# Window and context attention: handing transposed probabilities over per key block, and reordering the softmax scaling on the vector engine

A Trainium2 kernel in raw Bass, reviewed for correctness before it was run.

## The reference

~~~python
import jax
import jax.numpy as jnp
from jax import lax
import numpy as np
D_MODEL = 1024
BATCH = 1
SEQ = 256
DEPTH = 2
CTX_LEN = 256
GRID_W = 64
N_MOD = 9
NORM_EPS = 1e-6
D_FF = 2816
ATTN_HEADS = 8
ATTN_KV_HEADS = 2
ATTN_GROUP = ATTN_HEADS // ATTN_KV_HEADS
ATTN_HEAD_DIM = 128
WINDOW = 128
ATTN_BLOCK = 128
ROPE_THETA = 10000.0
GLA_HEADS = 4
GLA_KEY_DIM = 128
GLA_VALUE_DIM = 256
GLA_GATE_RANK = 16
GLA_GATE_TEMP = 16.0
GLA_CHUNK = 64
ATTN_Q_W = ATTN_HEADS * ATTN_HEAD_DIM
ATTN_KV_W = ATTN_KV_HEADS * ATTN_HEAD_DIM
GLA_K_W = GLA_HEADS * GLA_KEY_DIM
GLA_V_W = GLA_HEADS * GLA_VALUE_DIM
CTX_SIDE_COLS = (ATTN_KV_W, ATTN_KV_W, GLA_K_W, GLA_V_W, GLA_GATE_RANK, GLA_GATE_RANK)
QUERY_SIDE_COLS = (ATTN_Q_W, GLA_K_W, GLA_V_W, D_MODEL, D_MODEL)
N_CTX_SIDE = sum(CTX_SIDE_COLS)
IN_COLS = N_CTX_SIDE + sum(QUERY_SIDE_COLS)
kernel_name = 'hybrid_flow_backbone_block'
def split_cols(z, sizes):
    idx = [int(i) for i in np.cumsum(sizes)[:-1]]
    return jnp.split(z, idx, axis=-1)
def flip_time(t):
    return jnp.flip(t, axis=1)
def rmsnorm(x, w):
    x32 = x.astype(jnp.float32)
    y = x32 * lax.rsqrt(jnp.mean(x32 * x32, axis=-1, keepdims=True) + NORM_EPS)
    return (y * w.astype(jnp.float32)).astype(x.dtype)
def adaln(cond, w, b):
    m = (cond @ w + b)[..., None, :]
    return jnp.split(m, N_MOD, axis=-1)
def modulate(h, shift, scale):
    return h * (1 + scale) + shift
def swiglu(h, w13, w2):
    up, gate = jnp.split(h @ w13, 2, axis=-1)
    return (jax.nn.silu(gate) * up) @ w2
def axial_rope_tables(n_tokens):
    rows = n_tokens // GRID_W
    row = jnp.repeat(jnp.arange(rows), GRID_W).astype(jnp.float32)
    col = jnp.tile(jnp.arange(GRID_W), rows).astype(jnp.float32)
    half = ATTN_HEAD_DIM // 2
    inv_freq = ROPE_THETA ** (-jnp.arange(0, half, 2, dtype=jnp.float32) / half)
    ang_r = row[:, None] * inv_freq[None, :]
    ang_c = col[:, None] * inv_freq[None, :]
    return (jnp.cos(ang_r), jnp.sin(ang_r), jnp.cos(ang_c), jnp.sin(ang_c))
def rotate_pairs(x, cos, sin):
    x1, x2 = jnp.split(x.astype(jnp.float32), 2, axis=-1)
    cos = cos[:, None, :]
    sin = sin[:, None, :]
    return jnp.concatenate([x1 * cos - x2 * sin, x1 * sin + x2 * cos], axis=-1)
def axial_rope(x, tabs):
    cos_r, sin_r, cos_c, sin_c = tabs
    x_row, x_col = jnp.split(x, 2, axis=-1)
    return jnp.concatenate([rotate_pairs(x_row, cos_r, sin_r), rotate_pairs(x_col, cos_c, sin_c)], axis=-1).astype(x.dtype)
def window_attention(q, k, v, kc, vc, sink):
    B, S = q.shape[:2]
    L = kc.shape[1]
    nb = S // ATTN_BLOCK
    scale = ATTN_HEAD_DIM ** -0.5
    qb = q.reshape(B, nb, ATTN_BLOCK, ATTN_KV_HEADS, ATTN_GROUP, ATTN_HEAD_DIM)
    def band(t):
        tp = jnp.pad(t, ((0, 0), (ATTN_BLOCK, ATTN_BLOCK), (0, 0), (0, 0)))
        tp = tp.reshape(B, nb + 2, ATTN_BLOCK, ATTN_KV_HEADS, ATTN_HEAD_DIM)
        return jnp.concatenate([tp[:, :-2], tp[:, 1:-1], tp[:, 2:]], axis=2)
    kw, vw = band(k), band(v)
    qi = jnp.arange(ATTN_BLOCK)[:, None]
    kj = jnp.arange(3 * ATTN_BLOCK)[None, :] - ATTN_BLOCK
    key_pos = jnp.arange(nb)[:, None, None] * ATTN_BLOCK + kj[None]
    mask = (jnp.abs(kj - qi) <= WINDOW)[None] & (key_pos >= 0) & (key_pos < S)
    s_win = jnp.einsum('bnqhgd,bnkhd->bnhgqk', qb, kw).astype(jnp.float32) * scale
    s_win = jnp.where(mask[None, :, None, None], s_win, -jnp.inf)
    s_ctx = jnp.einsum('bnqhgd,blhd->bnhgql', qb, kc).astype(jnp.float32) * scale
    s_sink = jnp.broadcast_to(sink.reshape(ATTN_KV_HEADS, ATTN_GROUP, 1, 1).astype(jnp.float32), s_ctx.shape[:-1] + (1,))
    p = jax.nn.softmax(jnp.concatenate([s_win, s_ctx, s_sink], axis=-1), axis=-1).astype(v.dtype)
    p_win = p[..., :3 * ATTN_BLOCK]
    p_ctx = p[..., 3 * ATTN_BLOCK:3 * ATTN_BLOCK + L]
    o = jnp.einsum('bnhgqk,bnkhd->bnqhgd', p_win, vw) + jnp.einsum('bnhgql,blhd->bnqhgd', p_ctx, vc)
    return o.reshape(B, S, ATTN_Q_W)
def context_attention(qc, kc, vc, sink):
    B, L = qc.shape[:2]
    scale = ATTN_HEAD_DIM ** -0.5
    qg = qc.reshape(B, L, ATTN_KV_HEADS, ATTN_GROUP, ATTN_HEAD_DIM)
    s = jnp.einsum('blhgd,bmhd->bhglm', qg, kc).astype(jnp.float32) * scale
    s_sink = jnp.broadcast_to(sink.reshape(ATTN_KV_HEADS, ATTN_GROUP, 1, 1).astype(jnp.float32), s.shape[:-1] + (1,))
    p = jax.nn.softmax(jnp.concatenate([s, s_sink], axis=-1), axis=-1).astype(vc.dtype)
    o = jnp.einsum('bhglm,bmhd->blhgd', p[..., :L], vc)
    return o.reshape(B, L, ATTN_Q_W)
def gla_log_decay(lowrank, w, b):
    B, T = lowrank.shape[:2]
    logit = (lowrank @ w + b).astype(jnp.float32)
    return (jax.nn.log_sigmoid(logit) / GLA_GATE_TEMP).reshape(B, T, GLA_HEADS, GLA_KEY_DIM)
def gla_chunk_scan(q, k, v, g, s0):
    B, T, H, dk = q.shape
    dv = v.shape[-1]
    nc = T // GLA_CHUNK
    out_dtype = v.dtype
    def chunks(t):
        return jnp.moveaxis(t.astype(jnp.float32).reshape(B, nc, GLA_CHUNK, H, t.shape[-1]), 1, 0)
    causal = jnp.tril(jnp.ones((GLA_CHUNK, GLA_CHUNK), dtype=bool))
    def step(s, inp):
        qc, kc, vc, gc = inp
        b = jnp.cumsum(gc, axis=1)
        o_inter = jnp.einsum('bchd,bhde->bche', qc * jnp.exp(b), s)
        diff = b[:, :, None] - b[:, None, :]
        decay = jnp.exp(jnp.where(causal[None, :, :, None, None], diff, -jnp.inf))
        a = jnp.einsum('bijhd,bjhd->bhij', qc[:, :, None] * decay, kc)
        o_intra = jnp.einsum('bhij,bjhe->bihe', a, vc)
        b_last = b[:, -1]
        s_new = jnp.exp(b_last)[..., None] * s + jnp.einsum('bchd,bche->bhde', kc * jnp.exp(b_last[:, None] - b), vc)
        return s_new, o_inter + o_intra
    s_final, o = lax.scan(step, s0.astype(jnp.float32), (chunks(q), chunks(k), chunks(v), chunks(g)))
    o = jnp.moveaxis(o, 0, 1).reshape(B, T, H, dv).astype(out_dtype)
    return o, s_final
def gla_final_state(k, v, g):
    k = k.astype(jnp.float32)
    v = v.astype(jnp.float32)
    b = jnp.cumsum(g.astype(jnp.float32), axis=1)
    w = jnp.exp(b[:, -1:] - b)
    return jnp.einsum('bthd,bthe->bhde', k * w, v)
def gla_output(o, r, w):
    B, T = r.shape[:2]
    return rmsnorm(o, w).reshape(B, T, GLA_V_W) * jax.nn.silu(r)
def merge_branches(y_attn, y_gla, gate_a, gate_g, w_ba, w_bg, w_out):
    return (jax.nn.sigmoid(gate_a) * (y_attn @ w_ba) + jax.nn.sigmoid(gate_g) * (y_gla @ w_bg)) @ w_out
def mixer(h, hc, w_in, q_norm_w, k_norm_w, sink, gw_f, gb_f, gw_b, gb_b, gla_norm_w, w_ba, w_bg, w_out, tabs, need_ctx_out):
    B, S, _ = h.shape
    L = hc.shape[1]
    ak, av, gk, gv, glr_f, glr_b, aq, gq, gr, gate_a, gate_g = split_cols(h @ w_in, CTX_SIDE_COLS + QUERY_SIDE_COLS)
    akc, avc, gkc, gvc, glrc_f, glrc_b = split_cols(hc @ w_in[:, :N_CTX_SIDE], CTX_SIDE_COLS)
    q = axial_rope(rmsnorm(aq.reshape(B, S, ATTN_HEADS, ATTN_HEAD_DIM), q_norm_w), tabs)
    k = axial_rope(rmsnorm(ak.reshape(B, S, ATTN_KV_HEADS, ATTN_HEAD_DIM), k_norm_w), tabs)
    v = av.reshape(B, S, ATTN_KV_HEADS, ATTN_HEAD_DIM)
    kc = rmsnorm(akc.reshape(B, L, ATTN_KV_HEADS, ATTN_HEAD_DIM), k_norm_w)
    vc = avc.reshape(B, L, ATTN_KV_HEADS, ATTN_HEAD_DIM)
    y_attn = window_attention(q, k, v, kc, vc, sink)
    gla_scale = GLA_KEY_DIM ** -0.5
    qg = gq.reshape(B, S, GLA_HEADS, GLA_KEY_DIM) * gla_scale
    kg = gk.reshape(B, S, GLA_HEADS, GLA_KEY_DIM)
    vg = gv.reshape(B, S, GLA_HEADS, GLA_VALUE_DIM)
    g_f = gla_log_decay(glr_f, gw_f, gb_f)
    g_b = gla_log_decay(glr_b, gw_b, gb_b)
    kgc = gkc.reshape(B, L, GLA_HEADS, GLA_KEY_DIM)
    vgc = gvc.reshape(B, L, GLA_HEADS, GLA_VALUE_DIM)
    gc_f = gla_log_decay(glrc_f, gw_f, gb_f)
    gc_b = gla_log_decay(glrc_b, gw_b, gb_b)
    if need_ctx_out:
        aqc, gqc, grc, gate_ac, gate_gc = split_cols(hc @ w_in[:, N_CTX_SIDE:], QUERY_SIDE_COLS)
        qc = rmsnorm(aqc.reshape(B, L, ATTN_HEADS, ATTN_HEAD_DIM), q_norm_w)
        yc_attn = context_attention(qc, kc, vc, sink)
        qgc = gqc.reshape(B, L, GLA_HEADS, GLA_KEY_DIM) * gla_scale
        zero = jnp.zeros((B, GLA_HEADS, GLA_KEY_DIM, GLA_VALUE_DIM), jnp.float32)
        oc_f, s_f = gla_chunk_scan(qgc, kgc, vgc, gc_f, zero)
        oc_b, s_b = gla_chunk_scan(flip_time(qgc), flip_time(kgc), flip_time(vgc), flip_time(gc_b), zero)
        yc_gla = gla_output(oc_f + flip_time(oc_b), grc, gla_norm_w)
        yc = merge_branches(yc_attn, yc_gla, gate_ac, gate_gc, w_ba, w_bg, w_out)
    else:
        s_f = gla_final_state(kgc, vgc, gc_f)
        s_b = gla_final_state(flip_time(kgc), flip_time(vgc), flip_time(gc_b))
        yc = None
    o_f, _ = gla_chunk_scan(qg, kg, vg, g_f, s_f)
    o_b, _ = gla_chunk_scan(flip_time(qg), flip_time(kg), flip_time(vg), flip_time(g_b), s_b)
    y_gla = gla_output(o_f + flip_time(o_b), gr, gla_norm_w)
    y = merge_branches(y_attn, y_gla, gate_a, gate_g, w_ba, w_bg, w_out)
    return y, yc
def setup_inputs(seed: int = 0) -> dict:
    key = jax.random.key(seed)
    ks = jax.random.split(key, 24)
    f32 = jnp.float32
    def nrm(k, shape, scale):
        return jax.random.normal(k, shape, f32) * scale
    return {
        'x': nrm(ks[0], (BATCH, SEQ, D_MODEL), 1.0),
        'c': nrm(ks[1], (BATCH, D_MODEL), 1.0),
        'ctx': nrm(ks[2], (BATCH, CTX_LEN, D_MODEL), 1.0),
        'c_ctx': nrm(ks[3], (D_MODEL,), 1.0),
        'w_mod': nrm(ks[4], (DEPTH, D_MODEL, N_MOD * D_MODEL), 0.5 * D_MODEL ** -0.5),
        'b_mod': nrm(ks[5], (DEPTH, N_MOD * D_MODEL), 0.02),
        'norm_w': 1.0 + nrm(ks[6], (DEPTH, 3, D_MODEL), 0.02),
        'ffn1_w13': nrm(ks[7], (DEPTH, D_MODEL, 2 * D_FF), D_MODEL ** -0.5),
        'ffn1_w2': nrm(ks[8], (DEPTH, D_FF, D_MODEL), D_FF ** -0.5),
        'ffn2_w13': nrm(ks[9], (DEPTH, D_MODEL, 2 * D_FF), D_MODEL ** -0.5),
        'ffn2_w2': nrm(ks[10], (DEPTH, D_FF, D_MODEL), D_FF ** -0.5),
        'w_in': nrm(ks[11], (DEPTH, D_MODEL, IN_COLS), D_MODEL ** -0.5),
        'q_norm_w': 1.0 + nrm(ks[12], (DEPTH, ATTN_HEAD_DIM), 0.02),
        'k_norm_w': 1.0 + nrm(ks[13], (DEPTH, ATTN_HEAD_DIM), 0.02),
        'attn_sink': nrm(ks[14], (DEPTH, ATTN_HEADS), 0.5),
        'gla_gate_w_fwd': nrm(ks[15], (DEPTH, GLA_GATE_RANK, GLA_K_W), GLA_GATE_RANK ** -0.5),
        'gla_gate_b_fwd': nrm(ks[16], (DEPTH, GLA_K_W), 0.1),
        'gla_gate_w_bwd': nrm(ks[17], (DEPTH, GLA_GATE_RANK, GLA_K_W), GLA_GATE_RANK ** -0.5),
        'gla_gate_b_bwd': nrm(ks[18], (DEPTH, GLA_K_W), 0.1),
        'gla_norm_w': 1.0 + nrm(ks[19], (DEPTH, GLA_VALUE_DIM), 0.02),
        'w_branch_attn': nrm(ks[20], (DEPTH, ATTN_Q_W, D_MODEL), ATTN_Q_W ** -0.5),
        'w_branch_gla': nrm(ks[21], (DEPTH, GLA_V_W, D_MODEL), GLA_V_W ** -0.5),
        'w_out': nrm(ks[22], (DEPTH, D_MODEL, D_MODEL), D_MODEL ** -0.5),
    }
def reference(x, c, ctx, c_ctx, w_mod, b_mod, norm_w, ffn1_w13, ffn1_w2, ffn2_w13, ffn2_w2, w_in, q_norm_w, k_norm_w, attn_sink, gla_gate_w_fwd, gla_gate_b_fwd, gla_gate_w_bwd, gla_gate_b_bwd, gla_norm_w, w_branch_attn, w_branch_gla, w_out):
    tabs = axial_rope_tables(x.shape[1])
    cond = jax.nn.silu(c)
    cond_ctx = jax.nn.silu(c_ctx)
    xc = ctx
    for l in range(DEPTH):
        last = l == DEPTH - 1
        m = adaln(cond, w_mod[l], b_mod[l])
        mc = adaln(cond_ctx, w_mod[l], b_mod[l])
        x = x + 0.5 * m[2] * swiglu(modulate(rmsnorm(x, norm_w[l, 0]), m[0], m[1]), ffn1_w13[l], ffn1_w2[l])
        xc = xc + 0.5 * mc[2] * swiglu(modulate(rmsnorm(xc, norm_w[l, 0]), mc[0], mc[1]), ffn1_w13[l], ffn1_w2[l])
        h = modulate(rmsnorm(x, norm_w[l, 1]), m[3], m[4])
        hc = modulate(rmsnorm(xc, norm_w[l, 1]), mc[3], mc[4])
        y, yc = mixer(h, hc, w_in[l], q_norm_w[l], k_norm_w[l], attn_sink[l],
                      gla_gate_w_fwd[l], gla_gate_b_fwd[l], gla_gate_w_bwd[l], gla_gate_b_bwd[l],
                      gla_norm_w[l], w_branch_attn[l], w_branch_gla[l], w_out[l], tabs, not last)
        x = x + m[5] * y
        x = x + 0.5 * m[8] * swiglu(modulate(rmsnorm(x, norm_w[l, 2]), m[6], m[7]), ffn2_w13[l], ffn2_w2[l])
        if not last:
            xc = xc + mc[5] * yc
            xc = xc + 0.5 * mc[8] * swiglu(modulate(rmsnorm(xc, norm_w[l, 2]), mc[6], mc[7]), ffn2_w13[l], ffn2_w2[l])
    return x
_drawn_inputs = setup_inputs
def setup_inputs(seed=0):
    import zlib
    import numpy as np
    out = dict(_drawn_inputs(seed))
    spreads = {}
    factors = {'norm_w': 6.308,
     'q_norm_w': 8.0,
     'k_norm_w': 8.0,
     'attn_sink': 8.0,
     'gla_gate_w_fwd': 2.927,
     'gla_gate_b_fwd': 8.0,
     'gla_gate_w_bwd': 2.771,
     'gla_gate_b_bwd': 8.0,
     'gla_norm_w': 8.0}
    for name, (base, spread) in spreads.items():
        noise = np.random.default_rng([zlib.crc32(name.encode()), seed]).standard_normal(out[name].shape)
        drawn = base * np.exp(spread * noise) if base else spread * noise
        out[name] = jnp.asarray(drawn.astype(out[name].dtype))
    for name, factor in factors.items():
        out[name] = (out[name] * factor).astype(out[name].dtype)
    return out
~~~

## The kernel before

This version passed the check below.

Parts that the change does not touch are left out, as marked.

~~~python
from contextlib import ExitStack
import numpy as np
import concourse.bass as bass
import concourse.mybir as mybir
F32 = mybir.dt.float32
F32R = mybir.dt.float32r
U8 = mybir.dt.uint8
ALU = mybir.AluOpType
ACT = mybir.ActivationFunctionType
AX = mybir.AxisListType
P = 128
D = 1024
LN_EXP = "natural_log_exp_and_others"
KT = D // P
S = 256
T2 = 2 * S
NTB = T2 // P
DEPTH = 2
N_MOD = 9
EPS = 1e-6
D_FF = 2816
FT = D_FF // P
GROUPS = FT // 2
HEADS = 8
KVH = 2
GRP = HEADS // KVH
SCALE = P ** -0.5
GH = 4
DV = 256
RANK = 16
TEMP = 16.0
UW = 256
UN = KT * UW
COL = dict(ak=0, av=256, gk=512, gv=1024, lr=2048, aq=2080, gq=3104, gr=3616, ga=4640, gg=5664)
LEVELS = [64, 32, 16, 8, 4, 2, 1]
MOD_UNITS = N_MOD * D // UW
MOD_FIRST = 8
PAIR_AT = 2
MOD_GROUP = 4
FFN_SEGMENTS = [[(3, 4), (8, 2)], [(11, 2)], [(7, 2), (4, 0)], [(11, 0)]]
# ... lines 41 to 61 left out
START = schedule()
N_UNITS = START["end"]
def hybrid_backbone(nc, a, out):
    ctx = ExitStack()
    with ctx:
        def sb(name, shape, dt=F32, stack=ctx):
            return stack.enter_context(nc.sbuf_tensor(name, shape, dt))
        def sem(name):
            return ctx.enter_context(nc.semaphore(name))
        PS = ctx.enter_context(nc.psum_tensor("PS", [P, 8, 512], F32))
# ... lines 72 to 75 left out
        WH = sb("WH", [P, 2, UN], F32R)
        WL = sb("WL", [P, 2, UN], F32R)
# ... lines 78 to 81 left out
        Q_NORM, K_NORM, BIAS_F, BIAS_B, GLA_NORM = 0, 2, 4, 12, 20
# ... lines 83 to 112 left out
        with ExitStack() as r:
# ... lines 114 to 127 left out
            with ExitStack() as r2:
# ... lines 129 to 132 left out
                with ExitStack() as r3:
# ... lines 134 to 139 left out
                    A = sb("A", [P, T2], stack=r3)
# ... lines 141 to 208 left out
        at_prob = sem("at_prob")
        at_t = sem("at_t")
        at_pth = sem("at_pth")
        at_ptl = sem("at_ptl")
        at_out = sem("at_out")
        at_yh = sem("at_yh")
# ... lines 215 to 247 left out
        yg_f = sem("yg_f")
        yg_hi = sem("yg_hi")
        yg_ready = sem("yg_ready")
        out_t = sem("out_t")
        out_ready = sem("out_ready")
        wmod_d = [a["w_mod"][l].rearrange("(k p) c -> p k c", p=P) for l in range(DEPTH)]
        win_d = [a["w_in"][l].rearrange("(k p) c -> p k c", p=P) for l in range(DEPTH)]
        w13_d = [a[w][l].rearrange("(k p) c -> p k c", p=P) for l in range(DEPTH) for w in ("ffn1_w13", "ffn2_w13")]
        w2_d = [a[w][l].rearrange("(k p) c -> p k c", p=P) for l in range(DEPTH) for w in ("ffn1_w2", "ffn2_w2")]
        wba_d = [a["w_branch_attn"][l].rearrange("(k p) c -> p k c", p=P) for l in range(DEPTH)]
        wbg_d = [a["w_branch_gla"][l].rearrange("(k p) c -> p k c", p=P) for l in range(DEPTH)]
        wout_d = [a["w_out"][l].rearrange("(k p) c -> p k c", p=P) for l in range(DEPTH)]
        def half(t, par, e, rows):
            if rows:
                return t[:, par, e * UN // 2:(e + 1) * UN // 2]
            return t[:, par, :].rearrange("p (k e c) -> p e k c", k=KT, e=2)[:, e]
        def tokens(k):
            return T2 if k < 3 else S
        def ffn_norm(k):
            return 3 * (k // 2) + 2 * (k % 2)
        def qtokens(l):
            return T2 if l == 0 else S
        SETS = [[(kv, qb) for kv in range(KVH) for qb in range(qtokens(l) // P)] for l in range(DEPTH)]
        set0 = [0, len(SETS[0])]
        tile0 = 10
        def keys(qb):
            return (0, NTB) if qb < 2 else (S, 2)
        def nbase(name):
            return START[name]
        GROUPS0, MODQ0, groups, q0 = {}, {}, MOD_FIRST // MOD_GROUP, MOD_FIRST
        for k in range(2 * DEPTH):
            for s, (iters, fill) in enumerate(FFN_SEGMENTS[k]):
                GROUPS0[(k, s)], MODQ0[(k, s)] = groups, q0
                groups += iters if fill else 0
                q0 += iters * fill
        GROUPS0["end"] = groups
        MODS_FOR_NORM = [GROUPS0[(0, 0)], GROUPS0[(1, 0)], GROUPS0[(1, 0)], GROUPS0[(2, 0)], groups, groups]
        MODS_FOR_GATE = [GROUPS0[(1, 0)]] + MODS_FOR_NORM[1:]
        FIRST_PAIRS = {START[("ffn_in", k, s)]: GROUPS * k + sum(it for it, _ in FFN_SEGMENTS[k][:s]) + 1
                       for k in range(2 * DEPTH) for s, (_, fill) in enumerate(FFN_SEGMENTS[k]) if fill == 0}
        block = ctx.enter_context(nc.Block())
        @block.sync
        def _(sp):
            sp.dma_start(rows[0:16, 2, :], a["cond_rows"]).then_inc(rows_in, 16)
            sp.dma_start(ident[:], a["c_ident"]).then_inc(ident_in, 16)
            sp.dma_start(rows[0:72, 0, :], a["b_mod"][0].rearrange("(r p) -> r p", p=P)).then_inc(rows_in, 16)
            sp.dma_start(rows[0:72, 1, :], a["b_mod"][1].rearrange("(r p) -> r p", p=P)).then_inc(rows_in, 16)
            sp.dma_start(rows[0:48, 3, :], a["norm_w"].rearrange("l j (r p) -> (l j r) p", p=P)).then_inc(rows_in, 16)
            for at, name in ((Q_NORM, "q_norm_w"), (K_NORM, "k_norm_w"), (BIAS_F, "gla_gate_b_fwd"),
                             (BIAS_B, "gla_gate_b_bwd"), (GLA_NORM, "gla_norm_w")):
                src = a[name].rearrange("l (r p) -> (l r) p", p=P)
                sp.dma_start(rows[64 + at:64 + at + src.shape[0], 3, :], src).then_inc(rows_in, 16)
            def load(n, slot, view, shape, pair=0):
                if pair == 0 and not (isinstance(n, int) and n < 2):
                    sp.wait_ge(lo_ready, 2 * n - 2)
                if pair == 1:
# ... lines 304 to 329 left out
            for k in range(4):
                l = k // 2
                if k % 2 == 1:
                    n = START[("attn_proj", l)]
                    cols = [COL["av"], COL["ak"]] + [COL["aq"] + j * UW for j in range(4)]
                    for j, c in enumerate(cols):
                        load(n + j, (n + j) % 2, win_d[l][:, :, c:c + UW], KT)
                    n = START[("branch_a", l)]
# ... lines 338 to 343 left out
                    for pr in range(2):
                        cols += [COL["gk"] + pr * UW, COL["gq"] + pr * UW]
                        for h in (2 * pr, 2 * pr + 1):
                            cols += [COL["gv"] + h * UW, COL["gr"] + h * UW]
                    for j, c in enumerate(cols):
                        load(n + j, (n + j) % 2, win_d[l][:, :, c:c + UW], KT)
                    n = START[("branch_g", l)]
# ... lines 351 to 357 left out
                g0 = 0
                for s, (iters, fill) in enumerate(FFN_SEGMENTS[k]):
                    n, per = START[("ffn_in", k, s)], 2 + fill
                    with sp.Fori(0, iters) as i:
# ... lines 362 to 377 left out
        def _(pool):
# ... lines 379 to 386 left out
            def diffs(l, q):
                T = qtokens(l)
# ... lines 389 to 395 left out
                for v, m in enumerate(LEVELS):
# ... lines 397 to 408 left out
                    nc.gpsimd.tensor_tensor(ov[:, 1, :, 1, :], bv[:, 0, :, 1, :], fm, ALU.subtract)
                    nc.gpsimd.tensor_tensor(ov[:, 1, :, 0, :], bv[:, 1, :, 0, :], bm, ALU.subtract).then_inc(lv_diff, 1)
            for l in range(DEPTH):
                norm(3 * l, T2)
# ... lines 413 to 417 left out
        def _(act):
            def prep(n, par, rows=False, gate=None):
# ... lines 420 to 428 left out
                for e in range(2):
                    nc.scalar.copy(half(WH, par, e, rows), half(raw, par, e, rows)).then_inc(hi_ready, 1)
            act.wait_ge(vec_t, 3)
            nc.scalar.activation(condT[:], PS[:, 7, 0:16].rearrange("p (c k) -> p c k", c=2), ACT.Silu).then_inc(cond_silu, 1)
            act.wait_ge(cond_silu, 1)
            nc.scalar.copy(cst[:, :, 0:2].rearrange("p k c -> p c k"), condT[:]).then_inc(cst_hi, 1)
            prep(0, 0, rows=True)
            act.wait_ge(eps_ready, 1)
# ... lines 437 to 439 left out
            def ffn_start(n):
                k = 2 * (n // 3) + (n % 3) // 2
                return START[("ffn_in", k, 0)], k, FFN_SEGMENTS[k][0][1] if n % 3 != 1 else 0
            def first_mods(n):
                u, k, fill = ffn_start(n)
# ... lines 445 to 450 left out
            def norm(n, T, width=D):
# ... lines 452 to 455 left out
                act.wait_ge(ss_done, n + 1)
                nc.scalar.activation(rstd[:, 0:T], PS[:, 0, 0:T], ACT.Ln, bias=epsc[:, 0:1], scale=1.0 / width).then_inc(ln_done, 1)
                act.wait_ge(ln_done, n + 1)
                nc.scalar.activation(rstd[:, 0:T], rstd[:, 0:T], ACT.Exp, scale=-0.5).then_inc(rstd_done, 1)
                first_mods(n)
                for kt in range(KT):
                    if kt == PAIR_AT:
                        first_pair(n)
                    act.wait_ge(hf_done, KT * n + kt + 1)
                    nc.scalar.copy(hH[:, kt, 0:T], sq[:, kt, 0:T]).then_inc(h_hi, 1)
            def ffn(k):
                T, g0 = tokens(k), GROUPS * k
                done = 0
                nc.scalar.preload_act_table(ACT.Silu)
                for s, (iters, fill) in enumerate(FFN_SEGMENTS[k]):
                    n, per = START[("ffn_in", k, s)], 2 + fill
                    gb = g0 + done
# ... lines 473 to 483 left out
                    def hidden(i):
                        act.wait_ge(half_done, 2 * (n + per * (i + 1)))
                        nc.scalar.activation(sg[:, 1, 0:T], PS[:, 1, 0:T], ACT.Silu).then_inc(silu_done, 1)
                        act.wait_ge(gated_b, gb + i + 1)
                        nc.scalar.copy(hidH[:, bass.ds(2 * (i + done), 2), 0:T], sg[:, :, 0:T]).then_inc(hid_hi, 1)
                    if s:
                        first_preps(0)
# ... lines 491 to 502 left out
            def qk_tiles(l, j):
                return [(tile0 * l + 2 * (j - 1) + e, T2 if j == 1 else qtokens(l)) for e in range(2)]
            def attn_proj(l):
                n = START[("attn_proj", l)]
                prep(n + 1, (n + 1) % 2)
                act.wait_ge(half_done, 2 * (n + 1))
                nc.scalar.copy(vH[:], PS[:, 0:2, :].rearrange("p a (b c) -> p (a b) c", c=UW)).then_inc(v_hi, 1)
                def squares(j):
                    act.wait_ge(half_done, 2 * (n + j + 1))
                    for e, (t, T) in enumerate(qk_tiles(l, j)):
                        if t >= 2:
                            act.wait_ge(qk_ss, t - 1)
                        nc.scalar.activation(qsq[:, e, 0:T], PS[:, 2 * (j % 3) + e, 0:T], ACT.Square).then_inc(qk_sq, 1)
                def rsq(j):
                    for e, (t, T) in enumerate(qk_tiles(l, j)):
                        act.wait_ge(qk_ss, t + 1)
                        if t >= 2:
                            act.wait_ge(qk_n, t - 1)
                        nc.scalar.activation(qrs[:, e, 0:T], PS[:, 6 + e, 0:T], ACT.Ln, bias=epsc[:, 0:1], scale=1.0 / P).then_inc(qk_ln, 1)
                    for e, (t, T) in enumerate(qk_tiles(l, j)):
                        act.wait_ge(qk_ln, t + 1)
                        nc.scalar.activation(qrs[:, e, 0:T], qrs[:, e, 0:T], ACT.Exp, scale=-0.5).then_inc(qk_rs, 1)
                def split(j):
                    for e, (t, T) in enumerate(qk_tiles(l, j)):
                        act.wait_ge(qk_rot, t + 1)
                        dst = kH[:, e, 0:T] if j == 1 else actH[:, 2 * (j - 2) + e, 0:T]
                        nc.scalar.copy(dst, qn[:, e, 0:T]).then_inc(qk_hi, 1)
                for j in range(1, 8):
                    if j < 6:
                        prep(n + j + 1, (n + j + 1) % 2)
                        squares(j)
                    if 1 <= j - 1 < 6:
                        rsq(j - 1)
                    if 1 <= j - 2 < 6:
                        split(j - 2)
            def attention(l):
                A0, sets = set0[l], SETS[l]
                def exps(i):
                    kv, qb = sets[i]
                    k0, nkb = keys(qb)
                    act.wait_ge(at_nm, A0 + i + 1)
                    if A0 + i:
                        act.wait_ge(at_t, A0 + i)
                    for g in range(GRP):
                        nc.scalar.activation(prob[:, g, 0:nkb * P], PS[:, g, 0:nkb * P], ACT.Exp, bias=small[:, 8 + g:9 + g],
                                             scale=SCALE, accum_out=small[:, 16 + g:17 + g])
                    nc.scalar.activation(small[:, 24:28], small[:, 12:16], ACT.Exp).then_inc(at_exp, 1)
                exps(0)
                for i, (kv, qb) in enumerate(sets):
                    k0, nkb = keys(qb)
                    act.wait_ge(at_t, A0 + i + 1)
                    nc.scalar.copy(ptH[:, 0:nkb, :], PS[:, 4:4 + nkb, :]).then_inc(at_pth, 1)
                    if i + 1 < len(sets):
                        exps(i + 1)
                    act.wait_ge(at_out, A0 + i + 1)
                    nc.scalar.copy(actH[:, GRP * kv:GRP * (kv + 1), qb * P:(qb + 1) * P],
                                   PS[:, 4, :].rearrange("p (g q) -> p g q", g=GRP)).then_inc(at_yh, 1)
            def branch(l, which):
                T = qtokens(l)
                n = START[(("branch_a", "branch_g")[which], l)]
                c0 = 8 * l + 4 * which
                nc.scalar.preload_act_table(ACT.Sigmoid)
                with act.Fori(0, 4) as i:
                    prep(n + 2 * i + 1, (n + 1) % 2)
                    act.wait_ge(half_done, 2 * (n + 2 * i + 1))
                    act.wait_ge(br_done, c0 + i)
                    nc.scalar.activation(gate[:, :, 0:T], PS[:, 0:2, 0:T], ACT.Sigmoid).then_inc(sig_done, 1)
                    prep(n + 2 * i + 2, n % 2)
            def decay(l, h):
                q = GH * l + h
                act.wait_ge(lg_done, q + 1)
                if q:
                    act.wait_ge(lv_exp, 9 * q)
                for d, at in ((0, BIAS_F), (1, BIAS_B)):
                    act.wait_ge(lg_min, 2 * q + d + 1)
                    nc.scalar.activation(b2[:, d, :], PS[:, 4 + d, :], ACT.Abs, bias=vecT[:, at + GH * l + h:at + GH * l + h + 1]).then_inc(lg_abs, 1)
                act.wait_ge(lg_abs, 2 * q + 2)
                nc.scalar.activation(b2[:], b2[:], ACT.Exp, scale=-1.0).then_inc(lg_exp, 1)
                act.wait_ge(lg_exp, q + 1)
                nc.scalar.activation(b2[:], b2[:], ACT.Ln, bias=epsc[:, 1:2]).then_inc(lg_ln, 1)
            def gla_head(l, h, n):
# ... lines 584 to 591 left out
                if q:
                    act.wait_ge(st_step, 6 * q)
                nc.scalar.activation(dec[:, 0, :], bv[:, 0, :, P - 1], ACT.Exp, scale=1.0 / TEMP)
                nc.scalar.activation(dec[:, 1, :], bv[:, 1, :, 0], ACT.Exp, scale=1.0 / TEMP)
                act.wait_ge(lv_diff, 8 * q + 1)
                nc.scalar.activation(dq[:, 0, :, :], dq[:, 0, :, :], ACT.Exp, scale=1.0 / TEMP).then_inc(lv_exp, 1)
                act.wait_ge(diag_mm, q + 1)
                if q:
                    act.wait_ge(o_done, q)
                nc.scalar.activation(A[:, 0:T], PS[:, 5, 0:T], ACT.Copy, scale=2.0).then_inc(diag_ready, 1)
                act.wait_ge(half_done, 2 * (n + 1))
                nc.scalar.copy(gvn[:], PS[:, 0:2, :].rearrange("p a (b c) -> p (a b) c", c=DV)).then_inc(v_gla, 1)
                for i in range(1, 8):
                    act.wait_ge(lv_diff, 8 * q + i + 1)
                    nc.scalar.activation(dq[:, i % 2, :, 0:T], dq[:, i % 2, :, 0:T], ACT.Exp, scale=1.0 / TEMP).then_inc(lv_exp, 1)
                    if i == 1:
                        act.wait_ge(lv_mm, 8 * q + 1)
                        nc.scalar.copy(khn[:], PS[:, 6:8, :]).then_inc(kh_ready, 1)
                    if i == 3:
                        prep(n + 2, n % 2)
                act.wait_ge(lv_mm, 8 * q + 7)
                nc.scalar.activation(dq[:, 0, :, 0:T], b2[:, :, 0:T], ACT.Exp, scale=1.0 / TEMP).then_inc(lv_exp, 1)
                act.wait_ge(half_done, 2 * (n + 2))
                if q:
# ... lines 616 to 623 left out
                act.wait_ge(o_sq, oq)
                nc.scalar.activation(small[:, 36:36 + nb], small[:, 32:32 + nb], ACT.Ln, bias=epsc[:, 0:1], scale=1.0 / DV).then_inc(o_ln, 1)
                act.wait_ge(o_ln, q + 1)
                nc.scalar.activation(small[:, 40:40 + nb], small[:, 36:36 + nb], ACT.Exp, scale=-0.5).then_inc(o_rs, 1)
                if h < GH - 1:
                    decay(l, h + 1)
                for e in range(2):
                    act.wait_ge(yg_f, 2 * q + e + 1)
                    nc.scalar.copy(actH[:, 2 * h + e, 0:T], dq[:, 1, e, 0:T]).then_inc(yg_hi, 1)
            def o_sq_base(l, h):
                return (GH * NTB + 2 * h) if l else NTB * h
            def gla(l):
                n = START[("gla_proj", l)]
                prep(n + 1, (n + 1) % 2)
                act.wait_ge(half_done, 2 * (n + 1))
                nc.scalar.copy(lrT[:], PS[0:32, 0, :]).then_inc(lr_ready, 1)
                u = n + 1
                for pr in range(2):
                    for z in range(2):
                        T = T2 if z == 0 else qtokens(l)
# ... lines 644 to 648 left out
                        nc.scalar.activation(gkq[:, :, z, 0:T], PS[:, 2 * z:2 * z + 2, 0:T], ACT.Copy,
                                             scale=1.0 if z == 0 else SCALE).then_inc(kq_ready, 1)
                        u += 1
                    for h in (2 * pr, 2 * pr + 1):
                        gla_head(l, h, u)
                        u += 2
            def merge_split(l):
                T = qtokens(l)
                act.wait_ge(br_done, 8 * (l + 1))
                for kt in range(KT):
                    nc.scalar.copy(actH[:, kt, 0:T], merged[:, kt, 0:T]).then_inc(m_hi, 1)
            def out_proj(l):
                n = START[("out", l)]
# ... lines 662 to 677 left out
        def _(dve):
            def prep(n, par, rows=False):
                if isinstance(n, int) and n >= N_UNITS:
                    return
                for e in range(2):
                    dve.wait_ge(hi_ready, 2 * n + e + 1)
                    nc.vector.tensor_tensor(half(WL, par, e, rows), half(raw, par, e, rows),
                                            half(WH, par, e, rows).bitcast(F32), ALU.subtract).then_inc(lo_ready, 1)
            dve.wait_ge(vec_t, 1)
            nc.vector.tensor_copy(bmodT[:, 0:72], PS[:, 5, 0:72])
# ... lines 688 to 693 left out
            nc.vector.tensor_tensor(cst[:, :, 2:4].rearrange("p k c -> p c k"), condT[:],
                                    cst[:, :, 0:2].rearrange("p k c -> p c k").bitcast(F32), ALU.subtract).then_inc(cst_ready, 1)
            prep(0, 0, rows=True)
            for kt in range(KT):
# ... lines 698 to 730 left out
            def norm(n, T):
# ... lines 732 to 738 left out
                def lo(kt):
                    dve.wait_ge(h_hi, KT * n + kt + 1)
                    nc.vector.tensor_tensor(hL[:, kt, 0:T], sq[:, kt, 0:T], hH[:, kt, 0:T].bitcast(F32), ALU.subtract).then_inc(h_ready, 1)
                first_mods(n)
                for kt in range(KT):
# ... lines 744 to 764 left out
            def ffn(k):
                T, g0 = tokens(k), GROUPS * k
                done = 0
                for s, (iters, fill) in enumerate(FFN_SEGMENTS[k]):
                    n, per = START[("ffn_in", k, s)], 2 + fill
                    gb = g0 + done
# ... lines 771 to 784 left out
                    def hidden(i):
# ... lines 786 to 788 left out
                        nc.vector.tensor_tensor(hidL[:, bass.ds(2 * (i + done), 2), 0:T], sg[:, :, 0:T],
                                                hidH[:, bass.ds(2 * (i + done), 2), 0:T].bitcast(F32), ALU.subtract).then_inc(hid_lo, 1)
                    first_preps(0, s == 0)
                    with dve.Fori(0, iters - 1) as i:
# ... lines 793 to 810 left out
            def qk_tiles(l, j):
                return [(tile0 * l + 2 * (j - 1) + e, T2 if j == 1 else qtokens(l)) for e in range(2)]
            def attn_proj(l):
                n = START[("attn_proj", l)]
                prep(n + 1, (n + 1) % 2)
                dve.wait_ge(v_hi, l + 1)
                nc.vector.tensor_tensor(vL[:], PS[:, 0:2, :].rearrange("p a (b c) -> p (a b) c", c=UW),
                                        vH[:].bitcast(F32), ALU.subtract).then_inc(v_ready, 1)
                def normed(j):
                    for e, (t, T) in enumerate(qk_tiles(l, j)):
                        dve.wait_ge(qk_rs, t + 1)
                        if t >= 2:
# ... lines 823 to 826 left out
                def rotate(j):
                    for e, (t, T) in enumerate(qk_tiles(l, j)):
                        dve.wait_ge(qk_swap, t + 1)
                        nc.vector.tensor_tensor(qt[:, e, 0, :], qn[:, e, 0:S], ropeC[:], ALU.mult)
                        nc.vector.tensor_tensor(qt[:, e, 1, :], PS[:, 2 * (j % 3) + e, 0:S], ropeS[:], ALU.mult).then_inc(qk_parts, 1)
                    for e, (t, T) in enumerate(qk_tiles(l, j)):
                        dve.wait_ge(qk_parts, t + 1)
                        nc.vector.tensor_tensor(qn[:, e, 0:S], qt[:, e, 0, :], qt[:, e, 1, :], ALU.add).then_inc(qk_rot, 1)
                    for e, (t, T) in enumerate(qk_tiles(l, j)):
                        dve.wait_ge(qk_hi, t + 1)
                        hi = kH[:, e, 0:T] if j == 1 else actH[:, 2 * (j - 2) + e, 0:T]
                        lo = kL[:, e, 0:T] if j == 1 else actL[:, 2 * (j - 2) + e, 0:T]
                        nc.vector.tensor_tensor(lo, qn[:, e, 0:T], hi.bitcast(F32), ALU.subtract).then_inc(qk_ready, 1)
                for j in range(1, 8):
                    if j < 6:
                        prep(n + j + 1, (n + j + 1) % 2)
                    if 1 <= j - 2 < 6:
                        rotate(j - 2)
                    if 1 <= j - 1 < 6:
                        normed(j - 1)
            def attention(l):
                A0, sets = set0[l], SETS[l]
                def maxima(i):
                    kv, qb = sets[i]
                    k0, nkb = keys(qb)
                    dve.wait_ge(at_score, A0 + i + 1)
                    if qb < 2:
                        other = PS[:, 0:GRP, (1 - qb) * P:(2 - qb) * P]
                        nc.vector.tensor_tensor(other, other, amask[:, qb:qb + 1, :].to_broadcast([P, GRP, P]), ALU.add).then_inc(at_masked, 1)
                        dve.wait_ge(at_masked, masked(l, i) + 1)
                    nc.vector.tensor_reduce(small[:, 0:GRP], PS[:, 0:GRP, 0:nkb * P], AX.X, ALU.max).then_inc(at_max, 1)
                    dve.wait_ge(at_max, A0 + i + 1)
                    ns = negsink[:, HEADS * l + GRP * kv:HEADS * l + GRP * (kv + 1)]
                    nc.vector.scalar_tensor_tensor(small[:, 8:12], small[:, 0:GRP], -SCALE, ns, ALU.mult, ALU.min).then_inc(at_negmax, 1)
                    dve.wait_ge(at_negmax, A0 + i + 1)
                    nc.vector.tensor_tensor(small[:, 12:16], small[:, 8:12], ns, ALU.subtract).then_inc(at_nm, 1)
                def masked(l, i):
                    return sum(qb < 2 for s in SETS[:l] for _, qb in s) + sum(qb < 2 for _, qb in SETS[l][:i])
                maxima(0)
                for i, (kv, qb) in enumerate(sets):
                    k0, nkb = keys(qb)
                    dve.wait_ge(at_exp, A0 + i + 1)
                    nc.vector.tensor_tensor(small[:, 28:32], small[:, 16:20], small[:, 24:28], ALU.add).then_inc(at_den, 1)
                    dve.wait_ge(at_den, A0 + i + 1)
                    nc.vector.reciprocal(small[:, 28:32], small[:, 28:32]).then_inc(at_rden, 1)
                    dve.wait_ge(at_rden, A0 + i + 1)
                    for g in range(GRP):
                        ins = nc.vector.tensor_scalar(prob[:, g, 0:nkb * P], prob[:, g, 0:nkb * P], small[:, 28 + g:29 + g], None, ALU.mult)
                    ins.then_inc(at_prob, 1)
                    if i + 1 < len(sets):
                        maxima(i + 1)
                    dve.wait_ge(at_pth, A0 + i + 1)
                    nc.vector.tensor_tensor(ptL[:, 0:nkb, :], PS[:, 4:4 + nkb, :], ptH[:, 0:nkb, :].bitcast(F32), ALU.subtract).then_inc(at_ptl, 1)
                    dve.wait_ge(at_yh, A0 + i + 1)
                    heads, cols = slice(GRP * kv, GRP * (kv + 1)), slice(qb * P, (qb + 1) * P)
                    nc.vector.tensor_tensor(actL[:, heads, cols], PS[:, 4, :].rearrange("p (g q) -> p g q", g=GRP),
                                            actH[:, heads, cols].bitcast(F32), ALU.subtract).then_inc(at_yl, 1)
            def branch(l, which):
                T = qtokens(l)
                n = START[(("branch_a", "branch_g")[which], l)]
                c0 = 8 * l + 4 * which
                with dve.Fori(0, 4) as i:
                    prep(n + 2 * i + 1, (n + 1) % 2)
                    prep(n + 2 * i + 2, n % 2)
                    dve.wait_ge(half_done, 2 * (n + 2 * i + 2))
                    dve.wait_ge(sig_done, c0 + i + 1)
                    mv = merged[:, bass.ds(2 * i, 2), 0:T]
                    if which == 0:
                        nc.vector.tensor_tensor(mv, gate[:, :, 0:T], PS[:, 2:4, 0:T], ALU.mult).then_inc(br_done, 1)
                    else:
                        dve.wait_ge(br_done, c0 + i)
                        nc.vector.tensor_tensor(mpart[:, :, 0:T], gate[:, :, 0:T], PS[:, 2:4, 0:T], ALU.mult).then_inc(br_part, 1)
                        dve.wait_ge(br_part, 4 * l + i + 1)
                        nc.vector.tensor_tensor(mv, mv, mpart[:, :, 0:T], ALU.add).then_inc(br_done, 1)
            def decay_min(l, h):
                q = GH * l + h
                dve.wait_ge(lg_done, q + 1)
                for d, at in ((0, BIAS_F), (1, BIAS_B)):
                    nc.vector.tensor_scalar(dq[:, 0, d, :], PS[:, 4 + d, :], vecT[:, at + GH * l + h:at + GH * l + h + 1], 0.0,
                                            ALU.add, ALU.min).then_inc(lg_min, 1)
            def decay_sums(l, h):
                q = GH * l + h
                dve.wait_ge(lg_ln, q + 1)
                nc.vector.tensor_tensor(dq[:, 0, :, :], dq[:, 0, :, :], b2[:], ALU.subtract).then_inc(g_ready, 1)
                dve.wait_ge(g_ready, q + 1)
                for b in range(NTB):
# ... lines 913 to 917 left out
            def gla_head(l, h, n):
# ... lines 919 to 936 left out
                def state(which):
                    if which in (0, 3):
                        src = PS[:, 1 if which else 0, 0:DV]
                        nc.vector.tensor_copy(st[:, which, :], src).then_inc(st_step, 1)
                        return
                    d, s = divmod(which, 3)
                    blk = ((2, 3, 0), (3, 2, 1))[d][s]
# ... lines 944 to 994 left out
            def merge_split(l):
                T = qtokens(l)
                for kt in range(KT):
                    dve.wait_ge(m_hi, KT * l + kt + 1)
                    nc.vector.tensor_tensor(actL[:, kt, 0:T], merged[:, kt, 0:T], actH[:, kt, 0:T].bitcast(F32), ALU.subtract).then_inc(m_ready, 1)
            def out_proj(l):
                n = START[("out", l)]
# ... lines 1002 to 1026 left out
        def _(pe):
# ... lines 1028 to 1109 left out
            def ffn(k):
                T, g0 = tokens(k), GROUPS * k
                done = 0
                for s, (iters, fill) in enumerate(FFN_SEGMENTS[k]):
                    n, per = START[("ffn_in", k, s)], 2 + fill
                    gb = g0 + done
# ... lines 1116 to 1151 left out
            def qk_tiles(l, j):
                return [(tile0 * l + 2 * (j - 1) + e, T2 if j == 1 else qtokens(l)) for e in range(2)]
            def attn_proj(l):
                n = START[("attn_proj", l)]
                pe.wait_ge(x_ready, KT * (3 * l + 2))
                unit_rows(n, n % 2, 0, h0=KT * (3 * l + 1))
                def sums(j):
                    for e, (t, T) in enumerate(qk_tiles(l, j)):
                        pe.wait_ge(qk_sq, t + 1)
                        if t >= 2:
                            pe.wait_ge(qk_ln, t - 1)
                        mm(PS[:, 6 + e, 0:T], ones[:], qsq[:, e, 0:T], start=True, stop=True).then_inc(qk_ss, 1)
                def swaps(j):
                    for e, (t, T) in enumerate(qk_tiles(l, j)):
                        pe.wait_ge(qk_n, t + 1)
                        mm(PS[:, 2 * (j % 3) + e, 0:S], swap[:], qn[:, e, 0:S], start=True, stop=True).then_inc(qk_swap, 1)
# ... lines 1168 to 1177 left out
                        sums(j - 1)
            def attention(l):
                A0, sets = set0[l], SETS[l]
                def scores(i):
                    kv, qb = sets[i]
                    k0, nkb = keys(qb)
                    if i == 0:
                        pe.wait_ge(qk_ready, tile0 * (l + 1))
                    else:
                        pe.wait_ge(at_exp, A0 + i)
                    kc = slice(k0, k0 + nkb * P)
                    for g in range(GRP):
                        q = slice(qb * P, (qb + 1) * P)
                        ins = mm3(PS[:, g, 0:nkb * P], actH[:, GRP * kv + g, q], actL[:, GRP * kv + g, q],
                                  kH[:, kv, kc], kL[:, kv, kc], True, True)
                    ins.then_inc(at_score, 1)
                scores(0)
                for i, (kv, qb) in enumerate(sets):
                    k0, nkb = keys(qb)
                    if i + 1 < len(sets):
                        scores(i + 1)
                    pe.wait_ge(at_prob, A0 + i + 1)
                    if i:
                        pe.wait_ge(at_yl, A0 + i)
                    for b in range(nkb):
                        for g in range(GRP):
                            ins = nc.tensor.transpose(PS[:, 4 + b, g * P:(g + 1) * P], prob[:, g, b * P:(b + 1) * P], ident[:])
                    ins.then_inc(at_t, 1)
                    pe.wait_ge(at_ptl, A0 + i + 1)
                    for b in range(nkb):
                        kb = k0 // P + b
                        v = slice(kv * P, (kv + 1) * P)
                        ins = mm3(PS[:, 4, :], vH[:, kb, v], vL[:, kb, v], ptH[:, b, :], ptL[:, b, :], b == 0, b == nkb - 1)
                    ins.then_inc(at_out, 1)
            def branch(l, which):
                T = qtokens(l)
                n = START[(("branch_a", "branch_g")[which], l)]
                c0 = 8 * l + 4 * which
                if which == 0:
                    pe.wait_ge(at_yl, set0[l] + len(SETS[l]))
                else:
                    pe.wait_ge(yg_ready, GH * (l + 1))
                with pe.Fori(0, 4) as i:
                    pe.wait_ge(sig_done, c0 + i)
                    unit_cols(n + 2 * i, n % 2, 0, hH, hL, T)
                    pe.wait_ge(br_done, c0 + i)
                    unit_cols(n + 2 * i + 1, (n + 1) % 2, 2, actH, actL, T)
            def nothing():
                pass
            def logits(l, h):
                pe.wait_ge(gw_in, 32 * (l + 1))
                for d in range(2):
                    ins = mm(PS[:, 4 + d, :], gw[:, d, h * P:(h + 1) * P], lrT[:], start=True, stop=True)
                ins.then_inc(lg_done, 1)
            def turn(l, h):
                nb = qtokens(l) // P
                pe.wait_ge(on_ready, GH * l + h + 1)
                for e in range(2):
# ... lines 1236 to 1239 left out
            def gla_head(l, h, n):
# ... lines 1241 to 1272 left out
                def updates():
# ... lines 1274 to 1276 left out
                    for d, blocks in ((0, (2, 3, 0)), (1, (3, 2, 1))):
                        for s, b in enumerate(blocks):
                            o = PS[:, d, s * DV:(s + 1) * DV] if s < 2 else PS[:, 5, d * DV:(d + 1) * DV]
                            ins = mm(o, khn[:, d, b * P:(b + 1) * P], gvn[:, b, :], start=True, stop=True)
# ... lines 1281 to 1295 left out
                for b in range(nb):
# ... lines 1297 to 1302 left out
                    if w is not None:
                        parts.append((dq[:, 0, 1, blk], st[:, w, :]))
                    for z, (lhs, rhs) in enumerate(parts):
                        ins = mm(o, lhs, rhs, start=z == 0, stop=z == len(parts) - 1)
                ins.then_inc(o_done, 1)
                if h < GH - 1:
# ... lines 1309 to 1329 left out
            def out_proj(l):
                T = qtokens(l)
# ... lines 1332 to 1352 left out
_INPUTS = ["x", "ctx", "w_mod", "b_mod", "norm_w", "ffn1_w13", "ffn1_w2", "ffn2_w13", "ffn2_w2", "w_in", "q_norm_w",
# ... lines 1354 to 1372 left out
def kernel(**inputs):
# ... lines 1374 to 1379 left out
    aps = {n: nc.dram_tensor(f"in_{n}", v.shape, mybir.dt.from_np(v.dtype), kind="ExternalInput").ap() for n, v in arrays.items()}
    out = nc.dram_tensor("out_x", (1, S, D), F32, kind="ExternalOutput").ap()
# ... lines 1382 to 1385 left out
~~~

## The change

Within one attention set, the transposes, the high/low splits and the value matmuls used to hand over all key blocks at once. This version signals `at_t`, `at_pth` and `at_ptl` once per 128-key block, so splitting block b overlaps transposing block b+1, and the value matmul on block 0 can start before the last block is split. A helper `blocks0(l, i)` gives the running block count from which every wait is computed. The vector engine also normalises the next set's probabilities before waiting for the current set's output, so the tensor engine finds them ready.

~~~diff
--- before.py
+++ after.py
@@ -271,10 +271,10 @@
         set0 = [0, len(SETS[0])]
         tile0 = 10
         def keys(qb):
             return (0, NTB) if qb < 2 else (S, 2)
-        def nbase(name):
-            return START[name]
+        def blocks0(l, i):
+            return sum(keys(qb)[1] for m in range(l) for _, qb in SETS[m]) + sum(keys(qb)[1] for _, qb in SETS[l][:i])
         GROUPS0, MODQ0, groups, q0 = {}, {}, MOD_FIRST // MOD_GROUP, MOD_FIRST
         for k in range(2 * DEPTH):
             for s, (iters, fill) in enumerate(FFN_SEGMENTS[k]):
                 GROUPS0[(k, s)], MODQ0[(k, s)] = groups, q0
@@ -541,18 +541,19 @@
                     kv, qb = sets[i]
                     k0, nkb = keys(qb)
                     act.wait_ge(at_nm, A0 + i + 1)
                     if A0 + i:
-                        act.wait_ge(at_t, A0 + i)
+                        act.wait_ge(at_t, blocks0(l, i))
                     for g in range(GRP):
                         nc.scalar.activation(prob[:, g, 0:nkb * P], PS[:, g, 0:nkb * P], ACT.Exp, bias=small[:, 8 + g:9 + g],
                                              scale=SCALE, accum_out=small[:, 16 + g:17 + g])
                     nc.scalar.activation(small[:, 24:28], small[:, 12:16], ACT.Exp).then_inc(at_exp, 1)
                 exps(0)
                 for i, (kv, qb) in enumerate(sets):
                     k0, nkb = keys(qb)
-                    act.wait_ge(at_t, A0 + i + 1)
-                    nc.scalar.copy(ptH[:, 0:nkb, :], PS[:, 4:4 + nkb, :]).then_inc(at_pth, 1)
+                    for b in range(nkb):
+                        act.wait_ge(at_t, blocks0(l, i) + b + 1)
+                        nc.scalar.copy(ptH[:, b, :], PS[:, 4 + b, :]).then_inc(at_pth, 1)
                     if i + 1 < len(sets):
                         exps(i + 1)
                     act.wait_ge(at_out, A0 + i + 1)
                     nc.scalar.copy(actH[:, GRP * kv:GRP * (kv + 1), qb * P:(qb + 1) * P],
@@ -861,10 +862,10 @@
                     dve.wait_ge(at_negmax, A0 + i + 1)
                     nc.vector.tensor_tensor(small[:, 12:16], small[:, 8:12], ns, ALU.subtract).then_inc(at_nm, 1)
                 def masked(l, i):
                     return sum(qb < 2 for s in SETS[:l] for _, qb in s) + sum(qb < 2 for _, qb in SETS[l][:i])
-                maxima(0)
-                for i, (kv, qb) in enumerate(sets):
+                def scale(i):
+                    kv, qb = sets[i]
                     k0, nkb = keys(qb)
                     dve.wait_ge(at_exp, A0 + i + 1)
                     nc.vector.tensor_tensor(small[:, 28:32], small[:, 16:20], small[:, 24:28], ALU.add).then_inc(at_den, 1)
                     dve.wait_ge(at_den, A0 + i + 1)
@@ -872,12 +873,19 @@
                     dve.wait_ge(at_rden, A0 + i + 1)
                     for g in range(GRP):
                         ins = nc.vector.tensor_scalar(prob[:, g, 0:nkb * P], prob[:, g, 0:nkb * P], small[:, 28 + g:29 + g], None, ALU.mult)
                     ins.then_inc(at_prob, 1)
+                maxima(0)
+                scale(0)
+                for i, (kv, qb) in enumerate(sets):
+                    k0, nkb = keys(qb)
                     if i + 1 < len(sets):
                         maxima(i + 1)
-                    dve.wait_ge(at_pth, A0 + i + 1)
-                    nc.vector.tensor_tensor(ptL[:, 0:nkb, :], PS[:, 4:4 + nkb, :], ptH[:, 0:nkb, :].bitcast(F32), ALU.subtract).then_inc(at_ptl, 1)
+                    for b in range(nkb):
+                        dve.wait_ge(at_pth, blocks0(l, i) + b + 1)
+                        nc.vector.tensor_tensor(ptL[:, b, :], PS[:, 4 + b, :], ptH[:, b, :].bitcast(F32), ALU.subtract).then_inc(at_ptl, 1)
+                    if i + 1 < len(sets):
+                        scale(i + 1)
                     dve.wait_ge(at_yh, A0 + i + 1)
                     heads, cols = slice(GRP * kv, GRP * (kv + 1)), slice(qb * P, (qb + 1) * P)
                     nc.vector.tensor_tensor(actL[:, heads, cols], PS[:, 4, :].rearrange("p (g q) -> p g q", g=GRP),
                                             actH[:, heads, cols].bitcast(F32), ALU.subtract).then_inc(at_yl, 1)
@@ -1201,11 +1209,11 @@
                         pe.wait_ge(at_yl, A0 + i)
                     for b in range(nkb):
                         for g in range(GRP):
                             ins = nc.tensor.transpose(PS[:, 4 + b, g * P:(g + 1) * P], prob[:, g, b * P:(b + 1) * P], ident[:])
-                    ins.then_inc(at_t, 1)
-                    pe.wait_ge(at_ptl, A0 + i + 1)
+                        ins.then_inc(at_t, 1)
                     for b in range(nkb):
+                        pe.wait_ge(at_ptl, blocks0(l, i) + b + 1)
                         kb = k0 // P + b
                         v = slice(kv * P, (kv + 1) * P)
                         ins = mm3(PS[:, 4, :], vH[:, kb, v], vL[:, kb, v], ptH[:, b, :], ptL[:, b, :], b == 0, b == nkb - 1)
                     ins.then_inc(at_out, 1)
~~~

## The check

The check is the build for the chip, then a run in the instruction-level simulator with its race detector on. The run must end, and the outputs must be finite and agree with the reference within bounds. The ways it can end:

A. it passes
B. a data race: two accesses to the same memory (SBUF, PSUM or DRAM) that nothing orders, a PSUM bank conflict among them
C. a semaphore race: a wait that different increments can meet, or an increment or clear that is not ordered with a wait and can change what the wait sees
D. deadlock or hang: instructions wait on each other for ever, whether the build finds the cycle, the simulator stops, or the run times out
E. NaN or inf turns up in an output or on the way
F. wrong values: finite, but they differ from the reference by more than the check allows
G. a read of memory that was never written or still holds another tile's data, or an access out of bounds
H. the build refuses the kernel: no space, an operand or instruction that the hardware rules do not allow, or a check of the builder such as low-precision accumulation
I. the chip stops the program with an error

## The review, before the run

**Counts.** `keys(qb)[1]` is 4 for `qb < 2` and 2 otherwise. Layer 0 has qb 0..3 for each of two kv heads, which is 2·(4+4+2+2) = 24 blocks. Layer 1 has 2·(4+4) = 16.

- `at_t`: the tensor engine increments once per b, because `ins.then_inc(at_t, 1)` now sits inside the b loop.
- `at_pth` and `at_ptl`: one increment per b each, from the scalar and vector engines.
- All block waits are `blocks0(l, i) + b + 1`. Layer 1 starts at 24, exactly where layer 0 ends.
- `exps(i)` waits `at_t >= blocks0(l, i)`, meaning every transpose of set i-1 is done. For layer 1, i = 0 this is 24, which is reachable.
- Each semaphore has a single incrementing engine in program order, so no value can be met by another increment.
- `at_prob`: `scale(0)` plus one `scale(i + 1)` per non-final trip gives one per set, matching `at_prob, A0 + i + 1`.

**PSUM bank 4 (least trust).** It holds transposed block 0 and then the value accumulator.

- The first `mm3` now starts after `at_ptl >= blocks0 + 1` only. That increment follows the vector read of bank 4, which follows `at_pth`, hence the scalar read of bank 4.
- Both readers are therefore finished with bank 4. The splits still in flight read banks 5 to 7.
- All transposes precede the value matmuls in program order, so none lands in bank 4 during accumulation.
- The next set's transposes wait for `at_yl, A0 + i`. Banks 5 to 7 are free because the value loop has waited for the last `at_ptl`.
- While block b is read, the tensor engine writes bank 4+b+1. The vector engine reads bank 4+b only after the scalar engine has left it, so no two engines share a bank.

**`ptH` and `ptL`.** The next set overwrites them only after the scalar engine's `at_out` wait and the vector engine's `at_yh` wait at the end of trip i. Both follow the value matmuls that read the buffers.

**`prob`.** `scale(i+1)` waits `at_exp >= A0+i+2`. `exps(i+1)` itself waited for all transposes of set i, so the early in-place scaling cannot disturb transposes still reading. The next transposes wait on `at_prob`, and the next `exps` waits on `at_t`.

**`small`.**

- `scale(i+1)` still precedes `maxima(i+2)` on the vector engine. The `at_nm` that lets `exps(i+2)` overwrite 16:20 and 24:28 comes after those reads.
- Columns 8:16 are rewritten only after `at_score`, which follows `at_exp` of the previous set.
- Same-engine reads after writes keep `at_den` and `at_rden`. Reuse of 28:32 is separated by a full round through `at_prob`, `at_t` and `at_exp`.

**Deadlock.** In trip i the vector engine runs `maxima(i+1)`, the block splits, `scale(i+1)`, then waits `at_yh`.

- `exps(i+1)` needs `at_nm` from `maxima(i+1)` and the transposes of set i. Both come earlier and neither needs the value matmuls.
- The scalar engine issues `exps(i+1)` before it waits on `at_out`, so `scale(i+1)` can finish.
- The value matmuls need only `at_ptl`, already given before `scale(i+1)`. `at_out` then releases `at_yh`.
- `scores(i+1)` needs only `exps(i)`. On the last trip both guarded calls are skipped. No cycle.

**Scores banks 0 to 3.** `scores(i+2)` waits for `exps(i+1)`, and `maxima(i+1)` precedes that through `at_nm`. Unchanged.

**Shapes and scope.** `ptH[:, b, :]`, `ptL[:, b, :]` and `PS[:, 4 + b, :]` are each 128×512, with the same dtypes and `bitcast` as before. `scale(i)` derives its own `nkb`, so a move from a four-block to a two-block set is sized correctly.

**Numerics.** The arithmetic and the accumulation order over b are identical.

**Remaining exposure.** `nbase` is removed, and an omitted line could have called it or waited on `at_t`, `at_pth` or `at_ptl` with old counts. Every visible use goes through `START[...]`, and attention's visible downstream wait is on `at_yl`, whose count is unchanged.

A 92%, B 3%, C 1%, D 1%, E 0.5%, F 1%, G 0.5%, H 1%, I 0%

Forecast: A.

## The result

The version passed the check.

## Which parts matter

Each of these was run through the same check:

- the change without its part at lines 553 to 554 (from `act.wait_ge(at_t, A0 + i + 1)`) of the kernel before: failed with a data race ("PsumBankConflict: PSUM bank conflict (core 0): Activation READ(PS) and the earlier PE WRITE(PS) both use PSUM bank 5, partitions 0-31, and nothing orders them: the earlier instruction is PE instruction #2673 and engine Activation is only synchronized with PE instructions through #2669. Two engines may not access one 2048-byte PSUM bank within the same 32-partition quadrant at the same time, reads included and whether or not their bytes overlap (here partitions 0-127 on PE and 0-127 on Activation): the bank is one single-ported RAM per partition and the h")
- the change without its part at lines 876 to 879 (from `if i + 1 < len(sets):`) of the kernel before: deadlocked ("DeadlockException: Deadlock detected! / simulate(): machine quiescent with 65 timeline(s) still parked — deadlock: /   core 0 I-1005: parked on SemWait { wait: SyncWait { sync_type: semaphore, id: 188, ant_name: Some("b_ready"), wait_mode: sem_ge_imm, wait_value: Some(1), wait_reg: None }, receive_overhead_ns: 35 }")
- the change without its part at lines 1205 to 1208 (from `ins.then_inc(at_t, 1)`) of the kernel before: read memory that it had not written, or went out of bounds ("RuntimeError: Attempt to read data for sbuf tensor ptH (id: 49) accessed memory that's potentially conflicting with /   - sq (line 68, ")

## Why

The change holds because the three handoff semaphores changed unit together, from one per set to one per 128-key block, and every wait printed on them was recomputed.

**PE to ACT, banks 4 to 7.** PE increments `at_t` once per block, after that block's four transposes. ACT waits `act.wait_ge(at_t, blocks0(l, i) + b + 1)` and reads only `PS[:, 4 + b, :]`. The first run tests this. With the old wait, set 0 needs only `at_t` ≥ 1, which one block now satisfies, and the copy then reads all four banks.

The checker reported ACT reading bank 5, synchronised with PE through #2669, against PE write #2673. Four instructions apart fits `GRP` = 4 transposes per block. The old ACT copy would also give one `at_pth` per set where up to four are awaited, but the conflict came first.

**DVE to PE, `ptH` and `ptL`.** PE waits `pe.wait_ge(at_ptl, blocks0(l, i) + b + 1)` before the value matmul on block b. That increment follows DVE's subtraction, which follows `at_pth`, hence ACT's write of `ptH[:, b, :]`.

The third run tests this. With the old PE lines, set 0 gives `at_t` = 1. ACT copies block 0 and then waits for 2. DVE brings `at_ptl` to 1, which meets PE's single wait. By this count PE, after block 0, reads block 1 of `ptH`, not yet written; the tool reports a `ptH` read of memory potentially conflicting with `sq`, and the part of the message printed names no block.

**Bank 4, used twice.** It holds transposed block 0 and then the accumulator. The first value matmul may start while blocks 1 to 3 are still being split. By then `at_ptl` for block 0 shows that ACT and DVE have both finished with bank 4; the remaining splits use banks 5 to 7. Weakening the wait on block 0 could put a PE write beside ACT's or DVE's read of bank 4 (not run).

**The early `scale(i + 1)`.** It rewrites `prob` in place before DVE waits on `at_yh`. It waits on `at_exp`, and `exps(i + 1)` follows all of set i's `at_t` counts on ACT, so no transpose is still reading. There is no cycle: ACT issues `exps(i+1)` before its `at_out` wait, and DVE has already given every `at_ptl` of set i before `scale(i+1)`.

**The second run** says less than it seems to. How lines 876 to 879 were cut is not printed. If `def scale(i):` stayed while the new `maxima(0)`, `scale(0)` and loop header went, the old lines become, by their indentation, the tail of an uncalled function.

Then, in code order, ACT's first attention step is `exps(0)`, which waits on `at_nm`. Only `maxima` on DVE increments it, and no code that still runs calls `maxima`. PE's `scores(1)` then waits on `at_exp` from `exps(0)`. The printed waiter, on `b_ready`, would be downstream. A deadlock rather than a bank conflict fits this reading, but does not prove it.

**Not settled.** DVE's per-block `at_pth` wait and the move of `scale` were not tested alone. The `blocks0(l, i)` wait inside `exps` looks already met: ACT's preceding copies waited for the same count (not run). No run shows a gain in time.

## On a chip

The Trainium skill's page "PSUM — Partial Sum Buffer" says a bank collision ends in an error status and mostly wrong data for the colliding readers; in the printed attention loop the semaphores separate the engines per bank whatever their speeds, so different chip timing should not open one there. Its page "ScalarE: Activation LUTs" puts measured `exp` up to 165 ULP from the true value for inputs in [1,2), and nothing shown tells whether the simulator reproduces that. No run on a chip is shown.

## The review in hindsight

The forecast was right. What decided it was counting 24 blocks for layer 0 and matching every wait to `blocks0`, then treating bank 4 as the place of least trust and closing it through `at_ptl` back to `at_pth`. The two runs on the ACT and PE sides failed at handoffs the review had traced.

One weakness is small. The review credits the wait `at_t >= blocks0(l, i)` in `exps(i)` with protecting `prob`, without noticing that ACT's own copies already waited for that count for every set but the first. The conclusion stands either way.

Its remaining doubt, that an omitted line might use `nbase` or an old count, was fair for code not printed; the pass closed it.

## What to carry to other kernels

When a semaphore's unit changes from one per set to one per block, list every increment and every wait on it across all engines and convert them together. A wait left in the old unit need not block: it can pass early, and the runs here ended in a PSUM bank conflict on one side and a refused read of `ptH` on the other. Where a bank changes role mid-loop, check that the narrowed wait still covers every reader of that bank. When a run with a part left out fails, work out what code remained before taking the failure as evidence for one line.
